# A change to a kernel

A Trainium2 kernel in Tile. Each change is traced through the code before it is run; then its result is given, and at the end why.

## The inputs

From the reference program:

~~~python
D_MODEL = 1024
BATCH = 1
SEQ = 1024
DEPTH = 1
MIX_WIDTH = D_MODEL
ATTN_WIDTH = MIX_WIDTH // 2
CONV_WIDTH = MIX_WIDTH - ATTN_WIDTH
HEAD_DIM = 64
N_HEADS = ATTN_WIDTH // HEAD_DIM
DILATED_PATTERNS = ((128, 1), (512, 4), (2048, 16))
CONV_KERNEL = 31
N_EXPERTS = 16
CAPACITY_FACTOR = 2
D_FF_EXPERT = 2816
ROPE_THETA = 10000.0
EPS = 1e-6
NEG_INF = -1e30
IN_COLS = 3 * ATTN_WIDTH + 2 * CONV_WIDTH
kernel_name = "hybrid_dilated_attn_conformer_ec_moe"
_drawn_inputs = setup_inputs
def setup_inputs(seed: int = 0) -> dict:
    key = jax.random.key(seed)
    ks = jax.random.split(key, 16)
    f32 = jnp.float32
    nrm = lambda k, shape, scale: jax.random.normal(k, shape, f32) * scale
    return {
        "x": jax.random.normal(ks[0], (BATCH, SEQ, D_MODEL), f32),
        "norm1_g": 1.0 + nrm(ks[1], (D_MODEL,), 0.02),
        "w_in": nrm(ks[2], (D_MODEL, IN_COLS), D_MODEL ** -0.5),
        "q_norm_g": 1.0 + nrm(ks[3], (HEAD_DIM,), 0.02),
        "k_norm_g": 1.0 + nrm(ks[4], (HEAD_DIM,), 0.02),
        "conv_dw_w": nrm(ks[5], (CONV_KERNEL, CONV_WIDTH), CONV_KERNEL ** -0.5),
        "conv_dw_b": nrm(ks[6], (CONV_WIDTH,), 0.01),
        "conv_ln_g": 1.0 + nrm(ks[7], (CONV_WIDTH,), 0.02),
        "conv_ln_b": nrm(ks[8], (CONV_WIDTH,), 0.01),
        "w_out": nrm(ks[9], (MIX_WIDTH, D_MODEL), MIX_WIDTH ** -0.5),
        "norm2_g": 1.0 + nrm(ks[10], (D_MODEL,), 0.02),
        "w_router": nrm(ks[11], (D_MODEL, N_EXPERTS), D_MODEL ** -0.5),
        "w1": nrm(ks[12], (N_EXPERTS, D_MODEL, D_FF_EXPERT), D_MODEL ** -0.5),
        "w3": nrm(ks[13], (N_EXPERTS, D_MODEL, D_FF_EXPERT), D_MODEL ** -0.5),
        "w2": nrm(ks[14], (N_EXPERTS, D_FF_EXPERT, D_MODEL), D_FF_EXPERT ** -0.5),
    }
def setup_inputs(seed=0):
    import zlib
    import numpy as np
    out = dict(_drawn_inputs(seed))
    spreads = {}
    factors = {'norm1_g': 4.393,
     'q_norm_g': 8.0,
     'k_norm_g': 8.0,
     'conv_dw_b': 5.033,
     'conv_ln_g': 4.456,
     'conv_ln_b': 8.0,
     'norm2_g': 3.995}
    for name, (base, spread) in spreads.items():
        noise = np.random.default_rng([zlib.crc32(name.encode()), seed]).standard_normal(out[name].shape)
        drawn = base * np.exp(spread * noise) if base else spread * noise
        out[name] = __import__('jax').numpy.asarray(drawn.astype(out[name].dtype))
    for name, factor in factors.items():
        out[name] = (out[name] * factor).astype(out[name].dtype)
    return out
~~~

## The kernel

This version passes the check below. Parts that the changes do not touch are left out, as marked.

~~~python
import itertools
import math
from collections import deque
from contextlib import ExitStack
from functools import partial
import numpy as np
import concourse.bass as bass
import concourse.tile as tile
from concourse import mybir
from concourse.masks import make_identity
F32 = mybir.dt.float32
F32R = mybir.dt.float32r
I32 = mybir.dt.int32
U32 = mybir.dt.uint32
BF16 = mybir.dt.bfloat16
AF = mybir.ActivationFunctionType
ALU = mybir.AluOpType
AX = mybir.AxisListType
P = 128
S = 1024
D = 1024
H = 8
HD = 64
NE = 16
CAP = 128
FF = 2816
EPS = 1e-6
NEG = -1.0e30
TAPS = 31
PADC = 15
VW = 128
NT = S // P
NTILE = 11
VTAPS = (13, 7)
GC = 0
LOADS = {1: 2, 4: 6}
FA, FQ, FV = (5, 6), ((7, 4, 1), (5, 4, 1)), (6, 6, 3, 0)
def build(ctx, tc, nc, I, out, dbg=None, stop=None):
    dbg = dbg or {}
    V, A, G, T = nc.vector, nc.scalar, nc.gpsimd, nc.tensor
    slots = ctx.enter_context(tc.tile_pool(name="slots", bufs=1))
    small = ctx.enter_context(tc.tile_pool(name="small", bufs=1))
    dram = ctx.enter_context(tc.tile_pool(name="dram", bufs=1, space=bass.MemoryType.DRAM))
    uid = [0]
    def nm(s):
        uid[0] += 1
        return f"{s}_{uid[0]}"
    def slot(i, shape, dt=F32, name="t"):
        return slots.tile([P] + list(shape), dt, tag=f"s{i}", name=nm(name))
    def wide(i, shape, dt=F32, name="b"):
        return slots.tile([P] + list(shape), dt, tag=f"b{i}", name=nm(name))
    def sm(shape, dt=F32, name="c", tag="", bufs=None):
        return small.tile(list(shape), dt, name=nm(name), tag=tag or nm(name), bufs=bufs)
    banks = {}
    def psS(name="S"):
        return banks["S"].tile([P, 2, 512], F32, tag="S", name=nm(name))
    def psA(name="A"):
        return banks["pool"].tile([P, 512], F32, tag="A", name=nm(name))
    def psB(name="B"):
        return banks["pool"].tile([P, 512], F32, tag="B", name=nm(name))
    def psC(name="C"):
        return banks["pool"].tile([P, 2, 512], F32, tag="C", name=nm(name))
    def psT(name="T"):
        return banks["pool"].tile([P, 512], F32, tag="T", name=nm(name))
    def psM(name="M"):
        return banks["pool"].tile([P, 512], F32, tag="M", name=nm(name))
    def psum_pool(name):
        return tc.tile_pool(name=name, bufs=2, space=bass.MemoryType.PSUM)
    def mm3(ps, xh, xl, wh, wl, start, stop_):
        T.matmul(ps, xh, wh, start=start, stop=False)
        T.matmul(ps, xh, wl, start=False, stop=False)
        T.matmul(ps, xl, wh, start=False, stop=stop_)
    def rsqrt(x, n, name):
        r = None
        for r in rsqrt_steps(x, n, name):
            pass
        return r
# ... lines 78 to 80 left out
        V.tensor_scalar(a.bitcast(I32), x.bitcast(I32), 1, None, op0=ALU.logical_shift_right)
# ... lines 82 to 101 left out
    def load_raw(src, s, name):
        r = slot(s, [2048], F32, name)
        nc.sync.dma_start(r, src)
        return r
    def split(raw, hi, lo):
        A.activation(hi, raw, AF.Copy)
        V.tensor_tensor(lo, raw, hi.bitcast(F32), op=ALU.subtract)
# ... lines 109 to 113 left out
    def router_weights():
        V.tensor_tensor(wrr, wrr, g2t[:, :, None].to_broadcast([P, 8, NE]), op=ALU.mult)
        split(wrr, wr[:, :, 0], wr[:, :, 1])
# ... lines 117 to 139 left out
    def split_ab(i):
        raw = raw_ab[i] if i in raw_ab else load_raw(I["w_ab"][i], 8 + i % 2, "rawab")
        wh = slot(10 + 2 * (i % 2), [2, 8, P], F32R, "wabh")
        wl = slot(11 + 2 * (i % 2), [2, 8, P], F32R, "wabl")
        rv = raw.rearrange("p (a j c) -> p a j c", a=2, j=8)
        for a in range(2):
            split(rv[:, a], wh[:, a], wl[:, a])
        return wh, wl
    hT = [slot(j, [2, 1024], F32R, "hT") for j in range(8)]
    def split_h(half):
        c = slice(512 * half, 512 * half + 512)
        for j in range(8):
            src = xr[j // 2][:, j % 2, c]
            A.activation(hT[j][:, 0, c], src, AF.Copy, scale=g1[:, j:j + 1])
            V.scalar_tensor_tensor(hT[j][:, 1, c], src, g1[:, j:j + 1], hT[j][:, 0, c].bitcast(F32),
                                   op0=ALU.mult, op1=ALU.subtract)
# ... lines 156 to 177 left out
        pt = (psC("rb") if half == 0 else pt)
# ... lines 179 to 181 left out
    UW = S + 2 * PADC
# ... lines 183 to 187 left out
    def tap(E, out, acc, i, k):
        uv = u2[i // 2][:, i % 2, k:k + S]
        if acc is None:
            E.tensor_scalar(out, uv, cw[:, i, k:k + 1], cw[:, i, TAPS:TAPS + 1] if k == 0 else 0.0,
                            op0=ALU.mult, op1=ALU.add)
        else:
            E.scalar_tensor_tensor(out, uv, cw[:, i, k:k + 1], acc, op0=ALU.mult, op1=ALU.add)
    def taps(i, n, np_):
        ps = psC("cv").rearrange("p a b -> p (a b)")
        acc = acc2[i // 2][:, i % 2]
        for k in range(n):
            to = ps if k < np_ else acc
            tap(V, to, to if k else None, i, k)
            if k + 1 == np_:
                A.activation(acc, ps, AF.Copy)
            yield
    def taps_pool(i, k0, out, tmp):
        for k in range(k0, TAPS):
            if k == k0:
                tap(G, out, None, i, k)
            else:
                tap(G, tmp, None, i, k)
                G.tensor_tensor(out, out, tmp, op=ALU.add)
    conv = iter(())
    def fill(n):
        for _ in range(n):
            next(conv, None)
    def load_pieces(c):
        return [load_raw(I["w_qkv"][c, jh], 8 + jh, "rawqkv").rearrange("p (j c) -> p j c", j=4) for jh in range(2)]
    def piece_hi(raw, i):
        w = slot(10 + i, [2, 2, 512], F32R, "wqkv")
        A.activation(w[:, 0], raw[i // 2][:, 2 * (i % 2):2 * (i % 2) + 2], AF.Copy)
        return w
    def piece_lo(raw, i, w):
        V.tensor_tensor(w[:, 1], raw[i // 2][:, 2 * (i % 2):2 * (i % 2) + 2], w[:, 0].bitcast(F32), op=ALU.subtract)
# ... lines 223 to 257 left out
    vs = dram.tile([S + P, H * VW], F32, name="vs")
# ... lines 259 to 271 left out
    def z_pair(ps, tp, w):
        for j in range(8):
            wj = w[j // 2]
            for k in range(2):
                tok = slice((2 * tp + k) * P, (2 * tp + k + 1) * P)
                mm3(ps[:, k], hT[j][:, 0, tok], hT[j][:, 1, tok], wj[:, 0, j % 2], wj[:, 1, j % 2], j == 0, j == 7)
# ... lines 278 to 280 left out
    def rotate(c, tp, yt, s2):
# ... lines 282 to 295 left out
        for h0, h1 in ((0, 32), (32, 0)):
            V.tensor_tensor(t2[:, :, :, h0:h0 + 32], y4[:, :, :, h1:h1 + 32],
                            rope[:, 2 * c + 1, tt, None, h0:h0 + 32].to_broadcast([P, 2, H, 32]), op=ALU.mult)
        yield
        V.tensor_tensor(y4, y4, rope[:, 2 * c, tt, None, :].to_broadcast([P, 2, H, HD]), op=ALU.mult)
        yield
        for i in range(2):
            V.tensor_tensor(qkb[i][:, :, tt, c].rearrange("p a k d -> p k a d"),
                            yt.rearrange("p k (a d) -> p k a d", a=4)[:, :, 2 * i:2 * i + 2],
                            t2.rearrange("p k (a e) d -> p k a (e d)", a=4)[:, :, 2 * i:2 * i + 2], op=ALU.add)
    def mix(steps, others):
        others = list(others)
        n = 0
        for _ in steps:
            n += 1
            while others and others[0][0] <= n:
                others.pop(0)[1]()
        for _, f in others:
            f()
    yt2 = slot(22, [2, 2, 512], F32, "yt")
    before = None
    for c in range(2):
        raw = load_pieces(c + 1)
        for tp in range(4):
# ... lines 320 to 324 left out
            yt = yt2[:, tp % 2]
            A.activation(yt, ps, AF.Copy)
            s2 = sm([P, 16], F32, "s2", tag="s2", bufs=2)
            yh = yt.rearrange("p k (h d) -> p (k h) d", d=HD)
# ... lines 329 to 337 left out
    QQ = slot(23, [2, 1024], F32R, "QQ")
    KK = [None, None]
    stg = [None, None]
    def stage(hp, which, halves, bank):
        if halves[0] == 0:
            stg[which] = slot(8 + which, [2, 1024], F32R, "stg")
        for i, half in enumerate(halves):
            for t in range(4):
                T.transpose(bank[i][:, t * P:(t + 1) * P], qkb[hp // 2][:, hp % 2, 4 * half + t, which], ident)
        for i, half in enumerate(halves):
            c = slice(512 * half, 512 * half + 512)
            A.activation(stg[which][:, 0, c], bank[i], AF.Copy)
            V.tensor_tensor(stg[which][:, 1, c], bank[i], stg[which][:, 0, c].bitcast(F32), op=ALU.subtract)
    def stage_half(hp, which, half):
        stage(hp, which, (half,), [psM("st")])
    def spread(k2, which):
        rows = slice(64 * k2, 64 * k2 + 64)
        for i in range(2):
            to = slice(64 * i, 64 * i + 64)
            if which == 0:
                nc.sync.dma_start(QQ[to, k2].bitcast(F32), stg[0][rows, i].bitcast(F32))
            else:
                nc.sync.dma_start(KK[k2][to].bitcast(F32), stg[1][rows].bitcast(F32))
    vst = slot(22, [2, H, 2, HD], F32R, "vst")
    for tp in range(4):
# ... lines 363 to 366 left out
        for k in range(2):
            t = 2 * tp + k
            pv = ps[:, k].rearrange("p (h d) -> p h d", d=HD)
            A.activation(vst[:, k, :, 0], pv, AF.Copy, scale=rx[:, t:t + 1])
        for k in range(2):
            t = 2 * tp + k
            pv = ps[:, k].rearrange("p (h d) -> p h d", d=HD)
            V.scalar_tensor_tensor(vst[:, k, :, 1], pv, rx[:, t:t + 1], vst[:, k, :, 0].bitcast(F32),
                                   op0=ALU.mult, op1=ALU.subtract)
            nc.sync.dma_start(vs[64 + t * P:64 + (t + 1) * P, :],
                              vst[:, k].bitcast(F32).rearrange("p h a d -> p (h a d)"))
        if tp < 2 and stop != "z":
            bank = psC("st")
            stage(0, tp, (0, 1), [bank[:, 0], bank[:, 1]])
# ... lines 381 to 388 left out
    def conv_sum():
        assert next(conv, None) is None
        G.tensor_tensor(acc2[1][:, 0], acc2[1][:, 0], spare, op=ALU.add)
    if stop == "z":
        fill(TAPS * 3)
# ... lines 394 to 407 left out
    OW = HD + 2
    KK = [slot(1 + i, [2, 1024], F32R, "KK") for i in range(2)]
    VA = slot(3, [2, 8, VW], F32R, "VA")
    VL = sm([P, 2, VW], F32R, "VL")
# ... lines 412 to 414 left out
    VB = slot(5, [2, 8, VW], F32R, "VB")
    SP = [slot(6 + i, [2, 4, 256], F32, "SP") for i in range(2)]
    PT = [slot(10 + i, [2, 4, 2, P], F32R, "pT") for i in range(2)]
    O = slot(12, [2, NT, 2, HD], F32, "O")
    OB = mo[:, 3 * 256:].rearrange("p (k t c) -> p k t c", k=2, c=OW)
    OBn = slot(13, [2, 2, NT, OW], F32, "ob")
    stat = sm([P, NT, 2, H], F32, "stat")
    obs = dram.tile([S, H * OW], F32, name="obs")
# ... lines 423 to 426 left out
    small_ops = deque()
    def drip(k=1):
        while k and small_ops:
            if next(small_ops[0], "end") == "end":
                small_ops.popleft()
            else:
                k -= 1
    def drain():
        while small_ops:
            drip()
    units = [(h, grp, q4) for h in range(H) for grp in (1, 0) for q4 in range(2)]
    NU = len(units)
    V.memset(SP[0][:, 1, 0, 0:64], 0.0)
    V.memset(SP[1][:, 1, 3, 192:256], 0.0)
    def load_v(h):
        k2 = h % 2
        for r in range(4):
            nc.sync.dma_start(VB[:, k2, 2 * r:2 * r + 2].bitcast(F32), vs_b[:, r, :, h * VW:(h + 1) * VW])
        nc.sync.dma_start(VA[:, k2].bitcast(F32), vs_a[:, 0:8, h * VW:(h + 1) * VW])
        nc.sync.dma_start(VL[:, k2].bitcast(F32), vs_a[:, 8, h * VW:(h + 1) * VW])
    def keys(b):
        lo, hi = max(0, b * P - 64), min(S, b * P + 192)
        off = lo - (b * P - 64)
        return lo, hi, slice(off, off + hi - lo)
    def scores(n):
        h, grp, q4 = units[n]
# ... lines 453 to 455 left out
        for i in range(4):
# ... lines 457 to 461 left out
            else:
# ... lines 463 to 465 left out
                kl = Kl.rearrange("p (t r) -> p r t", r=4)[:, r]
                c = slice(0, 256)
            T.matmul(ps[:, i, c], q, kh, start=True, stop=False)
            T.matmul(ps[:, i, c], q, kl, start=False, stop=True)
        return ps
    def stats(n):
        h, grp, q4 = units[n]
        t = slice(4 * q4, 4 * q4 + 4)
        return stat[:, t, :, h] if grp == 0 else OB[:, h % 2, t, HD:OW]
    def maxima(n, ps):
        h, grp, q4 = units[n]
        s, st = SP[n % 2][:, (n // 2) % 2], stats(n)
        for i in range(4):
            b = 4 * q4 + i
            c, mk = (keys(b)[2], masks[:, 0]) if grp == 0 else (slice(0, 256), masks[:, 1 + b % 2])
            V.tensor_tensor_reduce(s[:, i, c], ps[:, i, c], mk[:, c], scale=1.0, scalar=-3.0e38, op0=ALU.add,
                                   op1=ALU.max, accum_out=st[:, i, 0:1])
            drip()
        ng = sm([P, 4], F32, "ng", tag="ng", bufs=4)
        V.tensor_scalar(ng, st[:, :, 0], -1.0, None, op0=ALU.mult)
        return ng
    def exponentials(n, ng):
        h, grp, q4 = units[n]
        s, st = SP[n % 2][:, (n // 2) % 2], stats(n)
        for i in range(4):
            c = keys(4 * q4 + i)[2] if grp == 0 else slice(0, 256)
            A.activation(s[:, i, c], s[:, i, c], AF.Exp, bias=ng[:, i:i + 1], accum_out=st[:, i, 1:2])
    def turned(n):
        s, pt = SP[n % 2][:, (n // 2) % 2], PT[n % 2]
        tp = [psT("pp") for _ in range(2)]
        ph = [pt[:, 0, 2 * ii:2 * ii + 2].rearrange("p i c q -> p (i c q)") for ii in range(2)]
        for ii in range(2):
            for i in range(2):
                for c in range(2):
                    T.transpose(tp[ii][:, (2 * i + c) * P:(2 * i + c + 1) * P],
                                s[:, 2 * ii + i, c * P:(c + 1) * P], ident)
            A.activation(ph[ii], tp[ii], AF.Copy)
            V.tensor_tensor(pt[:, 1, 2 * ii:2 * ii + 2].rearrange("p i c q -> p (i c q)"), tp[ii],
                            ph[ii].bitcast(F32), op=ALU.subtract)
            drip()
    def products(n):
        h, grp, q4 = units[n]
        k2, pt = h % 2, PT[n % 2]
        po = psM("po").rearrange("p (i a d) -> p i a d", a=2, d=HD)
        for i in range(4):
            b = 4 * q4 + i
            for c in range(2):
# ... lines 513 to 516 left out
                T.matmul(po[:, i], pt[:, 0, i, c], v, start=(c == 0), stop=(c == 1))
                T.matmul(po[:, i, 0], pt[:, 1, i, c], v[:, 0:HD], start=False, stop=(c == 1), skip_group_check=True)
        return po
    def gathered(n, po):
        h, grp, q4 = units[n]
        t = slice(4 * q4, 4 * q4 + 4)
        dst = O[:, (h // 2) % 2, t, h % 2] if grp == 0 else OB[:, h % 2, t, 0:HD]
        A.activation(dst, po[:, :, 0], AF.Copy)
        V.tensor_tensor(dst, po[:, :, 1], dst, op=ALU.add)
        if grp == 1 and q4 == 1:
            hw = slice(h * OW, (h + 1) * OW)
            for r in range(4):
                nc.sync.dma_start(obs_v[:, r, :, hw], OB[:, h % 2, 2 * r:2 * r + 2])
            nc.sync.dma_start(OBn[:, (h // 2) % 2, h % 2], obs_n[:, :, hw])
    attnT = [None, None]
    def mixT(c, half):
        if c >= 4:
            x = convT[2 * half + c % 4 // 2][:, c % 2]
        else:
            if attnT[half] is None:
                attnT[half] = wide(half, [4, 2, 512], F32R, "attnT")
            x = attnT[half][:, c]
        return x[:, 0], x[:, 1]
    def join(hp, E):
        a_ = sm([P, 4, 2, NT], F32, "jn", tag="jn", bufs=2)
        A_ = stat[:, :, :, 2 * hp:2 * hp + 2].rearrange("p t a h -> p a h t")
        B_ = OBn[:, hp % 2, :, :, HD:OW].rearrange("p h t a -> p a h t")
        V.tensor_tensor(a_[:, 0], A_[:, 0], B_[:, 0], op=ALU.max)
        yield
        V.tensor_tensor(a_[:, 1], A_[:, 0], a_[:, 0], op=ALU.subtract)
        yield
        V.tensor_tensor(a_[:, 2], B_[:, 0], a_[:, 0], op=ALU.subtract)
        yield
        A.activation(a_[:, 1:3], a_[:, 1:3], AF.Exp)
        yield
        V.tensor_tensor(a_[:, 0], a_[:, 1], A_[:, 1], op=ALU.mult)
        yield
        V.tensor_tensor(a_[:, 3], a_[:, 2], B_[:, 1], op=ALU.mult)
        yield
        V.tensor_tensor(a_[:, 0], a_[:, 0], a_[:, 3], op=ALU.add)
        yield
        V.reciprocal(a_[:, 3], a_[:, 0])
        yield
        V.tensor_tensor(a_[:, 1], a_[:, 1], a_[:, 3], op=ALU.mult)
        yield
        V.tensor_tensor(a_[:, 2], a_[:, 2], a_[:, 3], op=ALU.mult)
        yield
        o = O[:, hp % 2].rearrange("p t h d -> p h t d")
        bn = OBn[:, hp % 2, :, :, 0:HD]
        E.tensor_tensor(o, o, a_[:, 1, :, :, None].to_broadcast([P, 2, NT, HD]), op=ALU.mult)
        E.tensor_tensor(bn, bn, a_[:, 2, :, :, None].to_broadcast([P, 2, NT, HD]), op=ALU.mult)
        E.tensor_tensor(o, o, bn, op=ALU.add)
    def attn_turned(hp, half):
        pt = psM("aT")
        for t in range(4):
            T.transpose(pt[:, t * P:(t + 1) * P], O[:, hp % 2, 4 * half + t].rearrange("p h d -> p (h d)"), ident)
        xh, xl = mixT(hp, half)
        A.activation(xh, pt, AF.Copy)
        V.tensor_tensor(xl, pt, xh.bitcast(F32), op=ALU.subtract)
    xn = [slot(18 + i, [4, 512], F32, "xn") for i in range(2)]
    bst, mv = sm([P, NT, 6], F32, "bst"), sm([P, NT, 2], F32, "mv")
    def conv_tokens(t):
        pt, x_ = psM("cn"), xn[t // 4][:, t % 4]
        for i in range(4):
            T.transpose(pt[:, i * P:(i + 1) * P], acc2[i // 2][:, i % 2, t * P:(t + 1) * P], ident)
        A.activation(x_, pt, AF.Copy)
        V.bn_stats(bst[:, t], x_)
        V.bn_aggr(mv[:, t], bst[:, t])
    def conv_norm(half):
        ve = sm([P, 4], F32, "ve", tag="ve", bufs=2)
        V.tensor_scalar(ve, mv[:, 4 * half:4 * half + 4, 1], 1.0, EPS, op0=ALU.mult, op1=ALU.add)
        yield
        r = None
        for r in rsqrt_steps(ve, 4, "rl"):
            yield
        nb = sm([P, 4], F32, "nb", tag="nb", bufs=2)
        V.tensor_tensor(nb, mv[:, 4 * half:4 * half + 4, 0], r, op=ALU.mult)
        yield
        V.tensor_scalar(nb, nb, -1.0, None, op0=ALU.mult)
        for t in range(4):
            x_ = xn[half][:, t]
            G.tensor_scalar(x_, x_, r[:, t:t + 1], nb[:, t:t + 1], op0=ALU.mult, op1=ALU.add)
    convT = [None] * 4
    cvs = [None]
    def conv_turned(i, half):
# ... lines 602 to 606 left out
        pt = psT("cb")
# ... lines 608 to 610 left out
        A.activation(th, pt, AF.Tanh, scale=lnh[:, i, 0:1], bias=lnh[:, i, 1:2])
        A.activation(cv, pt, AF.Identity, scale=lnh[:, i, 0:1], bias=lnh[:, i, 1:2])
        V.scalar_tensor_tensor(cv, th, 1.0, cv, op0=ALU.add, op1=ALU.mult)
    def conv_split(i, half):
        xh, xl = mixT(4 + i, half)
        A.activation(xh, cvs[0][:, 1], AF.Copy)
        V.tensor_tensor(xl, cvs[0][:, 1], xh.bitcast(F32), op=ALU.subtract)
    wo = {}
    def load_wo(u_, s_raw):
        wo[u_] = [load_raw(I["w_out"][u_], s_raw, "rawwo").rearrange("p (j c) -> p j c", j=2)]
    def split_wo(u_, jj, s_hi, s_lo, E):
        if jj == 0:
            wo[u_] = [slot(s_hi, [2, 1024], F32R, "woh"), slot(s_lo, [2, 1024], F32R, "wol")] + wo[u_]
        hi, lo, raw = wo[u_]
        A.activation(hi[:, jj], raw[:, jj], AF.Copy)
        E.tensor_tensor(lo[:, jj], raw[:, jj], hi[:, jj].bitcast(F32), op=ALU.subtract)
    extra = {}
    def later(f, *args):
        small_ops.append(f(*args))
    def at(n, f, *args):
        extra.setdefault(n, []).append((f, args))
    for hp in range(3):
        for i in range(4):
            at(max(8 * hp - 2 + i, i // 2), stage_half, hp + 1, i // 2, i % 2)
        at(8 * hp + 9, later, join, hp, G)
        for half in range(2):
            at((13, 18, 21, 22, 30, 31)[2 * hp + half], attn_turned, hp, half)
# ... lines 638 to 640 left out
    at(5, router_weights)
    at(19, later, conv_norm, 0)
    at(25, later, conv_norm, 1)
    at(2, load_wo, 0, 22)
    at(24, load_wo, 2, 22)
# ... lines 646 to 661 left out
    for n in range(NU + 1):
# ... lines 663 to 668 left out
        if n < NU:
            turned(n)
            ng = ng_next
        for f, args in extra.get(n, ()):
            f(*args)
        if n + 2 < NU:
            pss[n % 2] = scores(n + 2)
        h = n // 4
        if n % 4 == 1 and h + 2 < H:
            spread(h % 2, 0)
            spread(h % 2, 1)
        if n % 4 == 0 and 1 <= h < H - 1:
            load_v(h + 1)
        fill(1)
    for jj in range(2):
        split_wo(1, jj, 22, 2, G)
    later(join, 3, V)
    if stop == "attn":
        drain()
        for half in range(2):
            attn_turned(3, half)
        for i in range(4):
            conv_turned(i, 1)
            conv_split(i, 1)
    for nm_, c0 in (("attnT", 0), ("convT", 4)):
        if nm_ in dbg:
            for c in range(4):
                for half in range(2):
                    nc.sync.dma_start(dbg[nm_][:, c, 512 * half:512 * half + 512], mixT(c0 + c, half)[0].bitcast(F32))
    if stop == "attn":
        order2.close()
        pools.close()
        return
    pools.close()
    banks["pool"] = pools.enter_context(psum_pool("psw"))
    HW = D + NE
    misc = slot(4, [D + 2 * P + NT + 2 * NE + 5 * P], F32, "misc")
    g2 = misc[:, 0:D]
    nc.sync.dma_start(g2, I["g2"].partition_broadcast(P))
    cs = misc[:, D:D + 2 * P + NT + 2 * NE]
    nc.sync.dma_start(cs, I["places"])
    same_e, before_t, is_t, is_e, place = (
        cs[:, a:b] for a, b in ((0, P), (P, 2 * P), (2 * P, 2 * P + NT), (2 * P + NT, 2 * P + NT + NE),
                                (2 * P + NT + NE, 2 * P + NT + 2 * NE)))
    W, gt, eq, run, pos = (misc[:, D + 2 * P + NT + 2 * NE + i * P:][:, 0:P] for i in range(5))
    h2s = dram.tile([S, HW], F32, name="h2s")
    top = slot(13, [S + 3 * CAP], F32, "top")
    col = [P * (t + (t > 2) + (t > 4)) for t in range(NT)]
    best = [(slice(0, 3 * P), 3 * P), (slice(3 * P, 6 * P), 6 * P), (slice(6 * P, 10 * P), 10 * P)]
    afall = sm([P, NE, NT], F32, "afall")
    same_b = sm([P, P], BF16, "same_b")
    G.tensor_copy(same_b, same_e)
    def largest(i):
        cols, dst = best[i]
        for k in range(CAP // 8):
            m8 = top[:, dst + 8 * k:dst + 8 * k + 8]
            V.max(m8, top[:, cols])
            yield
            if k + 1 < CAP // 8:
                V.match_replace(top[:, cols], m8, top[:, cols], -1.0)
                yield
    out_v = out.rearrange("(t p) d -> p t d", p=P)
    ss2 = sm([P, 8], F32, "ss2")
    xt2 = slot(3, [2, 1024], F32, "xt2")
    h22 = slot(10, [2, HW], F32, "h22")
    h2T2 = [slot(11 + i, [2, 8, P], F32R, "h2T") for i in range(2)]
    ORDER = (4, 5, 6, 7, 0, 1, 2, 3)
    class Token:
        def __init__(self, t):
            self.t, self.xt, self.h2, self.h2T = t, xt2[:, t % 2], h22[:, t % 2], h2T2[t % 2]
            nc.sync.dma_start(self.xt, x_v[:, t])
            self.ps = [psA("wo"), psB("wo")]
        def product(self, k0, k1):
            half_t, tt = self.t // 4, self.t % 4
            tok = slice(tt * P, (tt + 1) * P)
            for k in range(k0, k1):
                half, i, a = k // 24, k % 24 // 3, k % 3
                c = ORDER[i]
                wh, wl = wo[c // 2][:2]
                xh, xl = mixT(c, half_t)
                n_ = slice(512 * half, 512 * half + 512)
                w_ = wl[:, c % 2, n_] if a == 1 else wh[:, c % 2, n_]
                T.matmul(self.ps[half], (xl if a == 2 else xh)[:, tok], w_, start=i == 0 and a == 0,
                         stop=i == 7 and a == 2)
        def residual(self, half):
            n_ = slice(512 * half, 512 * half + 512)
            V.tensor_tensor(self.xt[:, n_], self.ps[half], self.xt[:, n_], op=ALU.add)
            if half:
                nc.sync.dma_start(out_v[:, self.t], self.xt)
                A.activation(self.h2[:, 0:D], self.xt, AF.Square, accum_out=ss2[:, self.t:self.t + 1])
        def turned(self, q):
            pt = psT("hT2")
            for j in range(4):
                T.transpose(pt[:, j * P:(j + 1) * P], self.xt[:, (4 * q + j) * P:(4 * q + j + 1) * P], ident)
            hh = self.h2T[:, 0, 4 * q:4 * q + 4].rearrange("p j t -> p (j t)")
            A.activation(hh, pt, AF.Copy)
            V.tensor_tensor(self.h2T[:, 1, 4 * q:4 * q + 4].rearrange("p j t -> p (j t)"), pt, hh.bitcast(F32),
                            op=ALU.subtract)
        def norm(self):
            ms2 = sm([P, 1], F32, "ms2", tag="ms2", bufs=2)
            V.tensor_scalar(ms2, ss2[:, self.t:self.t + 1], 1.0 / D, EPS, op0=ALU.mult, op1=ALU.add)
            for n, self.r in enumerate(rsqrt_steps(ms2, 1, "rh")):
                drip(n % 2)
        def scaled(self):
            A.activation(self.h2[:, 0:D], self.xt, AF.Copy, scale=self.r)
            G.tensor_tensor(self.h2[:, 0:D], self.h2[:, 0:D], g2, op=ALU.mult)
        def router(self):
            pr = psM("pr")
            for j in range(8):
                w_ = wr[:, j].rearrange("p a e -> p (a e)")
                T.matmul(pr[0:2 * NE, 0:P], w_, self.h2T[:, 0, j], start=(j == 0), stop=False)
                T.matmul(pr[0:2 * NE, 0:P], w_, self.h2T[:, 1, j], start=False, stop=(j == 7))
            self.lT = sm([2 * NE, P], F32, "lT", tag="lT", bufs=2)
            A.activation(self.lT, pr[0:2 * NE, 0:P], AF.Copy)
        def softmax(self):
            pl = psM("pl")
            T.transpose(pl[:, 0:2 * NE], self.lT, ident[0:2 * NE, 0:2 * NE])
            lg = sm([P, NE], F32, "lg", tag="lg", bufs=2)
            sc = sm([P, 4], F32, "rsc", tag="rsc", bufs=2)
            af = sm([P, NE], F32, "af", tag="af", bufs=2)
            self.afr = sm([P, NE, NT], F32, "afr", tag="afr", bufs=2)
            V.tensor_copy(lg, pl[:, 0:NE])
            drip()
            V.tensor_tensor(lg, pl[:, NE:2 * NE], lg, op=ALU.add)
            V.tensor_reduce(sc[:, 0:1], lg, axis=AX.X, op=ALU.max)
            V.tensor_scalar(sc[:, 1:2], sc[:, 0:1], self.r, -1.0, op0=ALU.mult, op1=ALU.mult)
            A.activation(af, lg, AF.Exp, scale=self.r, bias=sc[:, 1:2], accum_out=sc[:, 2:3])
            drip()
            V.reciprocal(sc[:, 3:4], sc[:, 2:3])
            V.tensor_scalar(self.afr, af[:, :, None].to_broadcast([P, NE, NT]), sc[:, 3:4], None, op0=ALU.mult)
            G.tensor_copy(afall[:, :, self.t], self.afr[:, :, 0])
            self.scaled()
            G.tensor_copy(self.h2[:, D:HW], self.afr[:, :, 0])
            nc.sync.dma_start(h2s[self.t * P:(self.t + 1) * P, :], self.h2)
        def spread(self):
            pa = psM("pa")
            T.transpose(pa[:, 0:P], self.afr.rearrange("p e g -> p (e g)"), ident)
            A.activation(top[:, col[self.t]:col[self.t] + P], pa[:, 0:P], AF.Copy)
    XT = (0, 11)
    HL = [(9, 22), (1, 18), (23, 2)]
    RAW = ["b1", 20, 21, "b2", "b3", 6, 7, 3, 10, 19, 5, "b0", 4]
    FIRST = [19, 5, "b0", "b1", 20, 21, "b2", "b3", 6, 7, 11, 3, 10, 19, 5, "b0", 4]
    nexp = NE if stop is None else 0 if stop == "route" else int(stop[1:])
    stream = []
    for e in range(nexp):
        for c in range(7):
            if c < 6:
                n_up = 2 if c < 5 else 1
                stream += [("w1", e, 2 * c + k) for k in range(n_up)] + [("w3", e, 2 * c + k) for k in range(n_up)]
            p_ = c - 1 if c else None
            if p_ is None and e:
                stream.append(("w2", e - 1, 10))
            elif p_ is not None and p_ < 5:
                stream += [("w2", e, 2 * p_), ("w2", e, 2 * p_ + 1)]
    if nexp:
        stream.append(("w2", nexp - 1, 10))
    raws, parts, wides = {}, {}, {}
    def load_to(n):
        for i in range(len(raws), min(n, len(stream))):
            nme, e, k = stream[i]
            s_ = FIRST[i] if i < len(FIRST) else RAW[(i - len(FIRST)) % len(RAW)]
            if isinstance(s_, str):
                a, b = int(s_[1:]) // 2, int(s_[1:]) % 2
                if i < len(FIRST) and not b and a not in wides:
                    wides[a] = wide(a, [2, 2048], F32, "raww")
                raws[i] = wides[a][:, b]
                nc.sync.dma_start(raws[i], I[nme][e, k])
            else:
                raws[i] = load_raw(I[nme][e, k], s_, "rw")
    def split_weight(i, E):
        a, b = HL[i % len(HL)]
        wh = slot(a, [2048], F32R, "wh")
        wl = slot(b, [2048], F32R, "wl")
        for hf in range(2):
            c = slice(1024 * hf, 1024 * hf + 1024)
            A.activation(wh[:, c], raws[i][:, c], AF.Copy)
            E.tensor_tensor(wl[:, c], raws[i][:, c], wh[:, c].bitcast(F32), op=ALU.subtract)
        parts[i] = wh, wl
    used = [0]
    def weight(key):
        i = used[0]
        used[0] += 1
        assert stream[i] == key
        load_to(i + 1)
        if i not in parts:
            split_weight(i, V)
        return parts.pop(i)
    conv_next = [partial(f, i, 1) for i in range(4) for f in (conv_turned, conv_split)]
    prev = Token(0)
    prev.product(0, 21)
    drain()
    prev.product(24, 45)
    attn_turned(3, 0)
    prev.product(21, 24)
    prev.residual(0)
    prev.product(45, 48)
    prev.turned(0)
    for t in range(1, NT + 1):
        cur = Token(t) if t < NT else None
        mm = cur.product if cur else (lambda a, b: None)
        prev.residual(1)
        mm(0, 8)
        prev.turned(1)
        prev.norm()
        drip(2)
        mm(8, 14)
        if conv_next and t > 1:
            conv_next.pop(0)()
        mm(14, 18)
        prev.router()
        if conv_next and t > 1:
            conv_next.pop(0)()
        mm(18, 23)
        prev.softmax()
        mm(23, 24)
        if cur:
            cur.residual(0)
        drip(4)
        mm(24, 32)
        if t == 1:
            attn_turned(3, 1)
        elif conv_next:
            conv_next.pop(0)()
        mm(32, 40)
        if t > 1 and conv_next:
            conv_next.pop(0)()
        if cur:
            cur.turned(0)
        drip(2)
        mm(40, 43)
        prev.spread()
        mm(43, 48)
        drip(3)
        if t - 1 in (2, 4):
            later(largest, 0 if t == 3 else 1)
        if t in LOADS:
            load_to(LOADS[t])
        prev = cur
    pw = psM("pw")
    T.transpose(pw[:, 0:P], afall.rearrange("p e t -> p (e t)"), ident)
    A.activation(W, pw[:, 0:P], AF.Copy)
    load_to(len(FIRST) - 4)
    for i in range(min(3, len(stream))):
        split_weight(i, G)
    later(largest, 2)
    drain()
    order2.close()
    pools.close()
    banks["pool"] = pools.enter_context(psum_pool("psp"))
    least = top[:, best[2][1] + CAP - 1:best[2][1] + CAP]
    cnt = sm([P, 2], F32, "cnt")
    V.tensor_scalar(gt, W, least, None, op0=ALU.is_gt)
    V.tensor_scalar(eq, W, least, None, op0=ALU.is_equal)
    V.tensor_reduce(cnt[:, 0:1], gt, axis=AX.X, op=ALU.add)
    V.tensor_reduce(cnt[:, 1:2], eq, axis=AX.X, op=ALU.add)
    pc = psM("pc")
    T.matmul(pc[:, 0:1], same_e, cnt[:, 0:1], start=True, stop=True)
    T.matmul(pc[:, 1:2], before_t, cnt[:, 1:2], start=True, stop=True)
    room = sm([P, 2], F32, "room")
    V.tensor_copy(room[:, 1:2], pc[:, 1:2])
    V.tensor_scalar(room[:, 0:1], pc[:, 0:1], -1.0, float(CAP), op0=ALU.mult, op1=ALU.add)
    V.tensor_tensor_scan(run, eq, eq, room[:, 1:2], op0=ALU.add, op1=ALU.bypass)
    V.scalar_tensor_tensor(eq, run, room[:, 0:1], eq, op0=ALU.is_le, op1=ALU.mult)
    V.tensor_tensor(gt, gt, eq, op=ALU.add)
    V.tensor_reduce(cnt[:, 0:1], gt, axis=AX.X, op=ALU.add)
    pc = psM("pc")
    T.matmul(pc[:, 0:1], before_t, cnt[:, 0:1], start=True, stop=True)
    V.tensor_copy(room[:, 1:2], pc[:, 0:1])
    V.tensor_tensor_scan(run, gt, gt, room[:, 1:2], op0=ALU.add, op1=ALU.bypass)
    V.tensor_tensor(pos, run, gt, op=ALU.mult)
    X = slot(12, [NT, P], BF16, "X")
    rows = psC("rows")
    for half in range(2):
        h4 = slice(4 * half, 4 * half + 4)
        V.tensor_tensor(X[:, h4], pos[:, None, :].to_broadcast([P, 4, P]),
                        is_t[:, h4, None].to_broadcast([P, 4, P]), op=ALU.mult)
        T.matmul(rows[:, half], same_b, X[:, h4].rearrange("p t k -> p (t k)"), start=True, stop=True)
    found = sm([P, 2, 8], U32, "found")
    for k in range(2):
        V.max_index(found[:, k], place[:, 8 * k:8 * k + 8], rows.rearrange("p a b -> p (a b)"))
    ff = sm([P, 16], F32, "ff")
    V.tensor_copy(ff, found.rearrange("p a b -> p (a b)"))
    fm = sm([P, NT, 16], F32, "fm")
    V.tensor_tensor(fm, ff[:, None, :].to_broadcast([P, NT, 16]), is_t[:, :, None].to_broadcast([P, NT, 16]),
                    op=ALU.mult)
    pg = psM("pg")
    T.matmul(pg[:, 0:NE], fm.rearrange("p g s -> p (g s)"), is_e, start=True, stop=True)
    idx = sm([P, NE], I32, "idx")
    V.tensor_copy(idx, pg[:, 0:NE])
    gate = sm([P, NE], F32, "gate")
    load_to(len(FIRST))
    if "idx" in dbg:
        nc.sync.dma_start(dbg["idx"], idx)
    pools.close()
    if stop == "route":
        return
    banks["pool"] = pools.enter_context(psum_pool("psm"))
    xy = slot(8, [HW + D], F32, "xy")
    hts = slot(12, [2, 2, 4, P], F32R, "hts")
    sg2 = slot(13, [2, 512], F32, "sg2")
    def gather(e):
        xe = xy[:, 0:HW]
        G.indirect_dma_start(out=xe, out_offset=None, in_=h2s[:, :],
                             in_offset=bass.IndirectOffsetOnAxis(ap=idx[:, e:e + 1], axis=0))
        return xe
    def transposed(e, xe):
        xT = slot(XT[e % 2], [2, 8, P], F32R, "xTe")
        for q in range(2):
            pt = psT("xeT")
            for j in range(4):
                T.transpose(pt[:, j * P:(j + 1) * P], xe[:, (4 * q + j) * P:(4 * q + j + 1) * P], ident)
            hh = xT[:, 0, 4 * q:4 * q + 4].rearrange("p j t -> p (j t)")
            A.activation(hh, pt, AF.Copy)
            V.tensor_tensor(xT[:, 1, 4 * q:4 * q + 4].rearrange("p j t -> p (j t)"), pt, hh.bitcast(F32),
                            op=ALU.subtract)
        G.tensor_copy(gate[:, e:e + 1], xe[:, D + e:D + e + 1])
        return xT
    def width(c):
        return 512 if c < 5 else 256
    def up(ps, nme, e, c, xT):
        w = width(c)
        for jh in range(2 if c < 5 else 1):
            wh, wl = weight((nme, e, 2 * c + jh))
            nj = 2048 // w
            for jj in range(nj):
                j = nj * jh + jj
                n_ = slice(jj * w, (jj + 1) * w)
                mm3(ps[:, 0:w], xT[:, 0, j], xT[:, 1, j], wh[:, n_], wl[:, n_], j == 0, j == 7)
    def h_turned(h, c):
        w = width(c)
        pt = psT("hT")
        for k in range(w // P):
            T.transpose(pt[:, k * P:(k + 1) * P], h[:, k * P:(k + 1) * P], ident)
        hT_ = hts[:, (c % 2)]
        hh = hT_[:, 0, 0:w // P].rearrange("p j t -> p (j t)")
        A.activation(hh, pt[:, 0:w], AF.Copy)
        V.tensor_tensor(hT_[:, 1, 0:w // P].rearrange("p j t -> p (j t)"), pt[:, 0:w], hh.bitcast(F32),
                        op=ALU.subtract)
        return hT_
    def down(py, hT_, e, c):
        for kk in range(0, width(c) // P, 2):
            u_ = 2 * c + kk // 2
            wh, wl = weight(("w2", e, u_))
            for k in range(2):
                f = 2 * u_ + k
                for half in range(2):
                    n_ = slice(k * 1024 + half * 512, k * 1024 + half * 512 + 512)
                    mm3(py[half], hT_[:, 0, kk + k], hT_[:, 1, kk + k], wh[:, n_], wl[:, n_],
                        f == 0, f == FF // P - 1)
    def store(py, e):
        ys = xy[:, HW:HW + D]
        for half in range(2):
            V.tensor_scalar(ys[:, 512 * half:512 * half + 512], py[half], gate[:, e:e + 1], None, op0=ALU.mult)
        G.indirect_dma_start(out=out[:, :], out_offset=bass.IndirectOffsetOnAxis(ap=idx[:, e:e + 1], axis=0),
                             in_=ys, in_offset=None, compute_op=ALU.add)
    xT = transposed(0, gather(0))
    ctx.enter_context(tc.manual_schedule(engines={mybir.EngineType.PE}))
    pend = None
    for e in range(nexp):
        py = [psM("y"), psM("y")]
        for c in range(6):
            w = width(c)
            pa, pb = psA("w1"), psB("w3")
            up(pa, "w1", e, c, xT)
            if pend is not None:
                hT_ = h_turned(*pend[:2])
            sg = sg2[:, c % 2]
            A.activation(sg[:, 0:w], pa[:, 0:w], AF.Silu)
            up(pb, "w3", e, c, xT)
            V.tensor_tensor(sg[:, 0:w], pb[:, 0:w], sg[:, 0:w], op=ALU.mult)
            if pend is not None:
                _, pc, ppy, pe = pend
                down(ppy, hT_, pe, pc)
                if pc == 5:
                    store(ppy, pe)
            pend = (sg, c, py, e)
            if c == GC and e + 1 < nexp:
                xe = gather(e + 1)
            if c == 4 and e + 1 < nexp:
                xT_next = transposed(e + 1, xe)
        if e + 1 < nexp:
            xT = xT_next
    sg, c, py, e = pend
# ... lines 1052 to 1054 left out
def layouts(inputs):
    f = {k: np.asarray(v) for k, v in inputs.items()}
    c = np.ascontiguousarray
    L = {}
# ... lines 1059 to 1088 left out
    L["places"] = np.concatenate([
        same, same & (t[:, None] < t[None, :]), t[:, None] == np.arange(NT), e[:, None] == np.arange(NE),
        16 * t[:, None] + np.arange(1, 17)], axis=1).astype(np.float32)
    p, k = np.arange(P)[:, None], np.arange(256)[None, :]
    m = np.full((P, 3, 256), NEG, np.float32)
    m[:, 0][np.abs(p + 64 - k) <= 64] = 0.0
    for b2 in range(2):
        t = p + b2 * P
        cnt = (np.abs(t - k) <= 64).astype(int) + ((t % 4) == (k % 4)).astype(int)
        m[:, 1 + b2][cnt == 1] = 0.0
        m[:, 1 + b2][cnt == 2] = math.log(2.0)
    L["masks"] = m
    return L
def kernel(**inputs):
# ... lines 1103 to 1105 left out
    L = layouts(inputs)
    aps, arrays = {}, {}
    for k, a in L.items():
        arrays[f"in_{k}"] = a
        aps[k] = nc.dram_tensor(f"in_{k}", a.shape, mybir.dt.from_np(a.dtype), kind="ExternalInput").ap()
    out = nc.dram_tensor("out_0_dram", (1, S, D), F32, kind="ExternalOutput").ap()
# ... lines 1112 to 1117 left out
~~~

## The check

Each version is built for the chip and then run in the instruction-level simulator with its race detector on. The run must end, and the outputs must be finite and agree with the reference within bounds. A version can fail by a data race, a semaphore race, a deadlock, NaN or inf, wrong values, a read of memory that it has not written, or a refusal by the build. The simulator fills memory that was never written with NaN and refuses most reads of bytes that still belong to an earlier tile. Tile gives a tile its slot at its first write; tiles of one tag take their slots in the order in which the code first writes them, while other ready work may be reordered; a deadlock over slots is found when the kernel is built.

## Change 1, to the kernel above

~~~diff
--- before.py
+++ after.py
@@ -710,27 +710,42 @@
     same_e, before_t, is_t, is_e, place = (
         cs[:, a:b] for a, b in ((0, P), (P, 2 * P), (2 * P, 2 * P + NT), (2 * P + NT, 2 * P + NT + NE),
                                 (2 * P + NT + NE, 2 * P + NT + 2 * NE)))
-    W, gt, eq, run, pos = (misc[:, D + 2 * P + NT + 2 * NE + i * P:][:, 0:P] for i in range(5))
+    W, gt, eq = (misc[:, D + 2 * P + NT + 2 * NE + i * P:][:, 0:P] for i in range(3))
+    run = misc[:, D + 5 * P + NT + 2 * NE:].rearrange("p (a k) -> p a k", a=2)
     h2s = dram.tile([S, HW], F32, name="h2s")
-    top = slot(13, [S + 3 * CAP], F32, "top")
-    col = [P * (t + (t > 2) + (t > 4)) for t in range(NT)]
-    best = [(slice(0, 3 * P), 3 * P), (slice(3 * P, 6 * P), 6 * P), (slice(6 * P, 10 * P), 10 * P)]
+    top = slot(13, [S + 6 * CAP], F32, "top")
+    best = [top[:, S + i * CAP:S + (i + 1) * CAP] for i in range(4)]
+    both = [top[:, S + (4 + i) * CAP:S + (5 + i) * CAP] for i in range(2)]
     afall = sm([P, NE, NT], F32, "afall")
     same_b = sm([P, P], BF16, "same_b")
     G.tensor_copy(same_b, same_e)
     def largest(i):
-        cols, dst = best[i]
+        c = top[:, 2 * P * i:2 * P * (i + 1)]
         for k in range(CAP // 8):
-            m8 = top[:, dst + 8 * k:dst + 8 * k + 8]
-            V.max(m8, top[:, cols])
+            m8 = best[i][:, 8 * k:8 * k + 8]
+            V.max(m8, c)
             yield
             if k + 1 < CAP // 8:
-                V.match_replace(top[:, cols], m8, top[:, cols], -1.0)
+                V.match_replace(c, m8, c, -1.0)
                 yield
+    def join_best(a, b):
+        x, y = both
+        V.tensor_tensor(x, a, b[:, ::-1], op=ALU.max)
+        yield
+        for k in range(7):
+            d = CAP >> (k + 1)
+            to = a if k == 6 else y
+            v, w = (z.rearrange("p (n h d) -> p n h d", h=2, d=d) for z in (x, to))
+            V.tensor_tensor(w[:, :, 0], v[:, :, 0], v[:, :, 1], op=ALU.max)
+            yield
+            V.tensor_tensor(w[:, :, 1], v[:, :, 0], v[:, :, 1], op=ALU.min)
+            yield
+            x, y = to, x
     out_v = out.rearrange("(t p) d -> p t d", p=P)
     ss2 = sm([P, 8], F32, "ss2")
     xt2 = slot(3, [2, 1024], F32, "xt2")
     h22 = slot(10, [2, HW], F32, "h22")
+    xf = misc[:, D + 2 * P + NT + 2 * NE:][:, 0:512]
     h2T2 = [slot(11 + i, [2, 8, P], F32R, "h2T") for i in range(2)]
     ORDER = (4, 5, 6, 7, 0, 1, 2, 3)
     class Token:
@@ -760,10 +775,13 @@
             pt = psT("hT2")
             for j in range(4):
                 T.transpose(pt[:, j * P:(j + 1) * P], self.xt[:, (4 * q + j) * P:(4 * q + j + 1) * P], ident)
-            hh = self.h2T[:, 0, 4 * q:4 * q + 4].rearrange("p j t -> p (j t)")
+            hh, hl = (self.h2T[:, i, 4 * q:4 * q + 4].rearrange("p j t -> p (j t)") for i in range(2))
             A.activation(hh, pt, AF.Copy)
-            V.tensor_tensor(self.h2T[:, 1, 4 * q:4 * q + 4].rearrange("p j t -> p (j t)"), pt, hh.bitcast(F32),
-                            op=ALU.subtract)
+            if self.t == NT - 1:
+                V.tensor_tensor(hl, pt, hh.bitcast(F32), op=ALU.subtract)
+            else:
+                A.activation(xf, pt, AF.Copy)
+                G.tensor_tensor(hl, xf, hh.bitcast(F32), op=ALU.subtract)
         def norm(self):
             ms2 = sm([P, 1], F32, "ms2", tag="ms2", bufs=2)
             V.tensor_scalar(ms2, ss2[:, self.t:self.t + 1], 1.0 / D, EPS, op0=ALU.mult, op1=ALU.add)
@@ -803,7 +821,7 @@
         def spread(self):
             pa = psM("pa")
             T.transpose(pa[:, 0:P], self.afr.rearrange("p e g -> p (e g)"), ident)
-            A.activation(top[:, col[self.t]:col[self.t] + P], pa[:, 0:P], AF.Copy)
+            A.activation(top[:, self.t * P:(self.t + 1) * P], pa[:, 0:P], AF.Copy)
     XT = (0, 11)
     HL = [(9, 22), (1, 18), (23, 2)]
     RAW = ["b1", 20, 21, "b2", "b3", 6, 7, 3, 10, 19, 5, "b0", 4]
@@ -867,40 +885,39 @@
         cur = Token(t) if t < NT else None
         mm = cur.product if cur else (lambda a, b: None)
         prev.residual(1)
-        mm(0, 8)
+        mm(0, 11)
         prev.turned(1)
+        drip(1)
         prev.norm()
-        drip(2)
-        mm(8, 14)
+        mm(11, 22)
         if conv_next and t > 1:
             conv_next.pop(0)()
-        mm(14, 18)
         prev.router()
+        mm(22, 24)
+        if cur:
+            cur.residual(0)
+        mm(24, 27)
         if conv_next and t > 1:
             conv_next.pop(0)()
-        mm(18, 23)
         prev.softmax()
-        mm(23, 24)
+        mm(27, 36)
+        drip(5)
         if cur:
-            cur.residual(0)
-        drip(4)
-        mm(24, 32)
+            cur.turned(0)
         if t == 1:
             attn_turned(3, 1)
         elif conv_next:
             conv_next.pop(0)()
-        mm(32, 40)
-        if t > 1 and conv_next:
-            conv_next.pop(0)()
-        if cur:
-            cur.turned(0)
-        drip(2)
-        mm(40, 43)
+        mm(36, 42)
         prev.spread()
-        mm(43, 48)
-        drip(3)
-        if t - 1 in (2, 4):
-            later(largest, 0 if t == 3 else 1)
+        drip(6)
+        mm(42, 48)
+        if t - 1 in (1, 3, 5):
+            later(largest, t // 2 - 1)
+        if t - 1 == 3:
+            later(join_best, best[0], best[1])
+        if t - 1 == 5:
+            later(join_best, best[0], best[2])
         if t in LOADS:
             load_to(LOADS[t])
         prev = cur
@@ -910,32 +927,36 @@
     load_to(len(FIRST) - 4)
     for i in range(min(3, len(stream))):
         split_weight(i, G)
-    later(largest, 2)
+    drain()
+    later(largest, 3)
     drain()
     order2.close()
     pools.close()
     banks["pool"] = pools.enter_context(psum_pool("psp"))
-    least = top[:, best[2][1] + CAP - 1:best[2][1] + CAP]
-    cnt = sm([P, 2], F32, "cnt")
+    least = sm([P, 1], F32, "least")
+    V.tensor_tensor(both[0], best[0], best[3][:, ::-1], op=ALU.max)
+    V.tensor_reduce(least, both[0], axis=AX.X, op=ALU.min)
     V.tensor_scalar(gt, W, least, None, op0=ALU.is_gt)
     V.tensor_scalar(eq, W, least, None, op0=ALU.is_equal)
-    V.tensor_reduce(cnt[:, 0:1], gt, axis=AX.X, op=ALU.add)
-    V.tensor_reduce(cnt[:, 1:2], eq, axis=AX.X, op=ALU.add)
+    zero = sm([P, 1], F32, "zero")
+    G.memset(zero, 0.0)
+    V.tensor_tensor_scan(run[:, 0], gt, gt, zero, op0=ALU.add, op1=ALU.bypass)
+    V.tensor_tensor_scan(run[:, 1], eq, eq, zero, op0=ALU.add, op1=ALU.bypass)
+    cnt = sm([P, 2], F32, "cnt")
+    V.tensor_copy(cnt, run[:, :, P - 1])
     pc = psM("pc")
-    T.matmul(pc[:, 0:1], same_e, cnt[:, 0:1], start=True, stop=True)
-    T.matmul(pc[:, 1:2], before_t, cnt[:, 1:2], start=True, stop=True)
-    room = sm([P, 2], F32, "room")
-    V.tensor_copy(room[:, 1:2], pc[:, 1:2])
-    V.tensor_scalar(room[:, 0:1], pc[:, 0:1], -1.0, float(CAP), op0=ALU.mult, op1=ALU.add)
-    V.tensor_tensor_scan(run, eq, eq, room[:, 1:2], op0=ALU.add, op1=ALU.bypass)
-    V.scalar_tensor_tensor(eq, run, room[:, 0:1], eq, op0=ALU.is_le, op1=ALU.mult)
+    T.matmul(pc[:, 0:2], before_t, cnt, start=True, stop=True)
+    T.matmul(pc[:, 2:3], same_e, cnt[:, 0:1], start=True, stop=True)
+    room = sm([P, 4], F32, "room")
+    V.tensor_copy(room[:, 0:2], pc[:, 0:2])
+    V.tensor_scalar(room[:, 2:3], pc[:, 2:3], -1.0, float(CAP), op0=ALU.mult, op1=ALU.add)
+    V.tensor_tensor(room[:, 3:4], room[:, 2:3], room[:, 1:2], op=ALU.subtract)
+    V.scalar_tensor_tensor(eq, run[:, 1], room[:, 3:4], eq, op0=ALU.is_le, op1=ALU.mult)
     V.tensor_tensor(gt, gt, eq, op=ALU.add)
-    V.tensor_reduce(cnt[:, 0:1], gt, axis=AX.X, op=ALU.add)
-    pc = psM("pc")
-    T.matmul(pc[:, 0:1], before_t, cnt[:, 0:1], start=True, stop=True)
-    V.tensor_copy(room[:, 1:2], pc[:, 0:1])
-    V.tensor_tensor_scan(run, gt, gt, room[:, 1:2], op0=ALU.add, op1=ALU.bypass)
-    V.tensor_tensor(pos, run, gt, op=ALU.mult)
+    V.tensor_scalar(run[:, 1], run[:, 1], room[:, 1:2], room[:, 2:3], op0=ALU.add, op1=ALU.min)
+    V.scalar_tensor_tensor(run[:, 0], run[:, 0], room[:, 0:1], run[:, 1], op0=ALU.add, op1=ALU.add)
+    pos = eq
+    V.tensor_tensor(pos, run[:, 0], gt, op=ALU.mult)
     X = slot(12, [NT, P], BF16, "X")
     rows = psC("rows")
     for half in range(2):
~~~

### Trace

1. Hunks in order.
   - `W, gt, eq` keep their places in `misc`. `run` becomes the last 2P columns viewed as [P, 2, P].
   - `top` (tag s13) grows to S+6·CAP, with four `best` areas and two `both` areas.
   - `largest(i)` works on 256 columns. `join_best` is a new generator.
   - `xf` is a 512-column view of `misc`.
   - `Token.turned` uses ACT and GpSimd for tokens 0 to 6.
   - `spread` writes `top` at `t*P`.
   - The token loop gets new `mm` ranges, new `drip` counts, fewer `conv_next` pops and new `later` calls.
   - After the loop there is an extra `drain()`, a new `least`, two scans up front, one `pc` bank with three columns, and `pos = eq`.

2. `misc` widths. The base is D+2P+NT+2NE and five P blocks follow it. `W`, `gt` and `eq` take blocks 0 to 2. `run` starts at D+5P+NT+2NE, which is base+3P, and leaves exactly 2P. `xf` covers blocks 0 to 3, so it overlaps `W`, `gt`, `eq` and `run[:, 0]`. The last use of `xf` is token 6, because `if self.t == NT - 1` sends token 7 to VectorE. `A.activation(W, pw[:, 0:P], AF.Copy)` comes after the loop in the same tile, so the dependence on the GpSimd read is tracked.

3. `top` size: 1024+768 = 1792 floats. `OBn` under the same tag s13 has 2·2·8·66 = 2112 floats, so the tag does not grow.

4. Is the new split in `turned` legal? ACT reads PSUM `pt` twice, into `hh` and into `xf`. GpSimd then reads `xf` and `hh`, both in SBUF, so it never touches PSUM, which the Trainium skill's PSUM page forbids it. `xf` has one copy: the second `q` overwrites it after GpSimd has read it, a write-after-read on a tracked tile. The values equal those of the old form.

5. `largest` and its inputs. At t=2 `prev` is token 1 and `prev.spread()` precedes `later(largest, 0)`, so columns 0 to 255 are written. At t=4 tokens 2 and 3 are in place, and at t=6 tokens 4 and 5. After the loop tokens 6 and 7 are in place before `largest(3)`. Sixteen rounds of eight give 128 descending values in each `best[i]`.

6. `join_best`. The maximum of `a[i]` and `b[127-i]` keeps the top 128 as a bitonic sequence. With d = 64, 32, ..., 1 the buffers alternate: k=0 reads `both[0]` and writes `both[1]`, k=1 goes back, and k=6 reads `both[0]` and writes `a`. No step reads its own output. `drip` only advances `small_ops[0]`, so `largest(1)` ends before the join that reads `best[1]`.

7. Threshold and ranks. `least` is the minimum of the top 128 of the union, which is the 128th value. `run[:, 0]` and `run[:, 1]` are local running counts of `gt` and `eq`, and their last columns give `cnt`. `pc[:, 0:2]` holds the counts of earlier token groups and `pc[:, 2:3]` the expert's total. The second `start=True` in that bank clears written-bits, not data, and nothing accumulates afterwards. `eq` keeps run1 ≤ room − before. `min(run1 + before, room)` is the number of kept ties, so the rank equals the old one. `pos = eq` is written after the last read of `eq`. `zero` is set by `G.memset` before the scans.

8. `product` boundaries in the loop. The new calls are 0–11, 11–22, 22–24, 24–27, 27–36, 36–42 and 42–48, without a gap. `cur.residual(0)` follows k=23, the last matmul of half 0. `cur.turned(0)` needs `xt[:, 0:512]`, which that residual wrote. This part holds.

9. The removed block `if t > 1 and conv_next: conv_next.pop(0)()` needs a count. `conv_next` holds 8 calls: `conv_turned` and `conv_split` for i = 0, 1, 2, 3, all with half 1. Before the change:
   - t=1 popped none, since the first two places are guarded by `t > 1`, the third takes `attn_turned(3, 1)`, and the fourth is guarded.
   - t=2 popped 4 and t=3 popped 4, so all eight were issued before t=4.

10. After the change three places remain: two `if conv_next and t > 1` and one `elif conv_next`. t=1 pops none, t=2 pops 3 and t=3 pops 3, six in all. At the start of t=4 `conv_turned(3, 1)` and `conv_split(3, 1)` are still in the list.

11. Does iteration t=4 need them before its first pop? `cur = Token(4)`, so `half_t = 4 // 4 = 1`. The first product call is `mm(0, 11)`. At k=9: half 0, i = 9//3 = 3, a = 0, c = ORDER[3] = 7. `mixT(7, 1)` gives `convT[2*1 + 7 % 4 // 2][:, 1]`, which is `convT[3][:, 1]`. k=9 uses `xh` with `wh`, and k=10 uses `xh` with `wl`. The first pop of that iteration comes only after `mm(11, 22)`, which also takes k=11, the read of `xl`.

12. Who else writes `convT[3][:, 1]`? `conv_split(i, half)` is printed in full and writes `xh, xl = mixT(4 + i, half)`. Index 3 with half 1 appears in the printed calls only in `conv_next` and in the `stop == "attn"` branch, which is not run here. The left-out lines of `conv_turned` hide where `convT[3]` gets its tile. `conv_split(2, 1)`, already popped as the sixth call, writes `convT[3][:, 0]`, so the tile exists by then and its second half does not yet have data.

13. Could Tile move the later write ahead of the matmul? No. The write comes after the read in the code, so it is a write-after-read and is ordered behind it. The matmul at k=9 therefore reads bytes of the tile that nothing has written under this tile: either NaN fill or an earlier tile's data in that slot, whose read the simulator refuses. The missing order is in program text, so it is no race; the engines are ordered exactly as written.

14. Forecast. The selection arithmetic in steps 5 to 7 and the `xf` reuse hold. The fault in steps 9 to 13 is certain on every schedule: token 4's matmuls at k=9 to 11 read `convT[3][:, 1]` before `conv_split(3, 1)` writes it. NaN or wrong sums would be the consequence, but the read itself comes first. The expected outcome is a refused read of memory that is unwritten or still belongs to an earlier tile.

Verdict before the run: it reads memory that it has not written, or goes out of bounds (chance of passing: 4 in 100).

### Result

The version read memory that it had not written, or went out of bounds.

~~~text
RuntimeError: Attempt to read data for sbuf tensor convT_588_4637 (id: 366) accessed memory that's potentially conflicting with
  - SP_290_2011 (line 49, 
~~~

## Trying a fix

Steps 9 to 13 found this. The message's convT_588 matches `convT[3]`, read by token 4's k=9, and SP_290 matches the older `SP` tile made by `slot(6 + i, ...)`; its line 49 is cut. The repair must issue all eight `conv_next` calls before `Token(4)`'s products.

~~~diff
--- before.py
+++ after.py
@@ -910,4 +910,6 @@
             conv_next.pop(0)()
         mm(36, 42)
+        if t > 1 and conv_next:
+            conv_next.pop(0)()
         prev.spread()
         drip(6)
~~~

With four places, t=2 and t=3 pop four calls each, so `conv_split(3, 1)` is written in the code before `mm(0, 11)` of t=4. The new `drip` counts, product ranges and selection stay. The extra pop takes another `psT` bank from the rotation, as the version before the change did. Remaining risk is a second fault in the selection or in the `xf` reuse; the recount finds none. Chance of passing: 88 in 100.

The patched version passed the check.

The run confirms that the restored pop clears the refusal; the patched version was not run on a chip. The patch cures the fault and gives up only the dropped fourth place. A pop after `mm(42, 48)` would also be early enough. "The repair must issue all eight `conv_next` calls before `Token(4)`'s products" is too strict: the products at k=0 to 8 do not read `convT[3][:, 1]`, so the eighth call must only stand before k=9. "the extra pop takes another `psT` bank" is false: the new place issues `conv_split(1, 1)` and `conv_split(3, 1)`, which take none. That the message's tile is `convT[3]` rests on left-out lines.

## Why change 1 failed

The rule is that Tile orders a read behind the writes that come before it in the code; a write placed later is ordered behind the read. The failure follows from that order and the check's stated refusal of an earlier tile's bytes.

A read placed ahead of its write gets no wait for that write, so a chip would multiply the old `SP` bytes into token 4 (inferred, not run).

The trace in hindsight. The forecast was right, by the real cause. Steps 9 to 11 decided it, and their counts hold. Step 13 left open NaN fill or an earlier tile's data; the message settles it as an `SP` tile's bytes. Step 12 admits that the place where `convT[3]` gets its tile stands in left-out lines of `conv_turned`, and the verdict did not need it. The failure itself settled nothing about the threshold, rank and `xf` steps, but the patched version keeps those lines and passed the check.

To carry over. When a change removes or moves the places that pop a queue of deferred writes, count the pops per iteration, guards included, and see that each entry is popped, in the code's order, before the first read that needs its write.
